# A change to a kernel

A Trainium2 kernel in Tile. Each change is traced through the code before it is run; then its result is given, and at the end why.

## The inputs

From the reference program:

~~~python
D_MODEL = 2048
BATCH = 1
SEQ = 256
DEPTH = 2
N_MEM = 256
N_MIXERS = 2
N_DIFF_LAYERS = (DEPTH + 1) // 2
N_MLA_LAYERS = DEPTH // 2
ROPE_THETA = 500000.0
Q_BLOCK = 128
EPS = 1e-6
DA_HEAD_DIM = 128
DA_HEADS = D_MODEL // (2 * DA_HEAD_DIM)
DA_ROT = DA_HEAD_DIM // 4
MLA_NOPE = 128
MLA_ROPE = 64
MLA_V = 128
MLA_HEADS = D_MODEL // MLA_V
MLA_Q_LORA = D_MODEL // 4
MLA_KV_LORA = D_MODEL // 4
CA_HEADS = 4
CA_HEAD_DIM = 128
D_FF = 4 * D_MODEL
kernel_name = "hybrid_diffattn_mla_memxattn_sqrelu"
_drawn_inputs = setup_inputs
def setup_inputs(seed: int = 0) -> dict:
    key = jax.random.key(seed)
    ks = jax.random.split(key, 22)
    D = D_MODEL
    return {
        "x": _normal(ks[0], (BATCH, SEQ, D), 1.0),
        "mem": _normal(ks[1], (BATCH, N_MEM, D), 1.0),
        "positions": jnp.broadcast_to(jnp.arange(SEQ, dtype=jnp.int32), (BATCH, SEQ)),
        "attn_norm": _gain(ks[2], (DEPTH, D)),
        "cross_norm": _gain(ks[3], (DEPTH, D)),
        "mlp_norm": _gain(ks[4], (DEPTH, D)),
        "mem_norm": _gain(ks[5], (D,)),
        "final_norm": _gain(ks[6], (D,)),
        "da_wqkv": _normal(ks[7], (N_DIFF_LAYERS, D, 3 * D), D ** -0.5),
        "da_lambda": _normal(ks[8], (N_DIFF_LAYERS, 4, DA_HEAD_DIM), 0.1),
        "da_subln": _gain(ks[9], (N_DIFF_LAYERS, 2 * DA_HEAD_DIM)),
        "da_wo": _normal(ks[10], (N_DIFF_LAYERS, D, D), D ** -0.5),
        "mla_wdown": _normal(ks[11], (N_MLA_LAYERS, D, MLA_Q_LORA + MLA_KV_LORA + MLA_ROPE), D ** -0.5),
        "mla_q_norm": _gain(ks[12], (N_MLA_LAYERS, MLA_Q_LORA)),
        "mla_kv_norm": _gain(ks[13], (N_MLA_LAYERS, MLA_KV_LORA)),
        "mla_wuq": _normal(ks[14], (N_MLA_LAYERS, MLA_Q_LORA, MLA_HEADS * (MLA_NOPE + MLA_ROPE)), MLA_Q_LORA ** -0.5),
        "mla_wukv": _normal(ks[15], (N_MLA_LAYERS, MLA_KV_LORA, MLA_HEADS * (MLA_NOPE + MLA_V)), MLA_KV_LORA ** -0.5),
        "mla_wo": _normal(ks[16], (N_MLA_LAYERS, MLA_HEADS * MLA_V, D), (MLA_HEADS * MLA_V) ** -0.5),
        "ca_wq": _normal(ks[17], (DEPTH, D, CA_HEADS * CA_HEAD_DIM), D ** -0.5),
        "ca_wkv": _normal(ks[18], (DEPTH, D, 2 * CA_HEADS * CA_HEAD_DIM), D ** -0.5),
        "ca_wo": _normal(ks[19], (DEPTH, CA_HEADS * CA_HEAD_DIM, D), (CA_HEADS * CA_HEAD_DIM) ** -0.5),
        "mlp_wup": _normal(ks[20], (DEPTH, D, D_FF), D ** -0.5),
        "mlp_wdown": _normal(ks[21], (DEPTH, D_FF, D), D_FF ** -0.5),
    }
def setup_inputs(seed=0):
    import zlib
    import numpy as np
    out = dict(_drawn_inputs(seed))
    spreads = {}
    factors = {'cross_norm': 8.0,
     'mlp_norm': 2.703,
     'mem_norm': 8.0,
     'final_norm': 2.789,
     'da_subln': 3.83,
     'mla_q_norm': 8.0,
     'mla_kv_norm': 8.0}
    for name, (base, spread) in spreads.items():
        noise = np.random.default_rng([zlib.crc32(name.encode()), seed]).standard_normal(out[name].shape)
        drawn = base * np.exp(spread * noise) if base else spread * noise
        out[name] = __import__('jax').numpy.asarray(drawn.astype(out[name].dtype))
    for name, factor in factors.items():
        out[name] = (out[name] * factor).astype(out[name].dtype)
    return out
~~~

## The kernel

This version passes the check below. Parts that the changes do not touch are left out, as marked.

~~~python
import math
from contextlib import ExitStack
import numpy as np
import concourse.bass as bass
import concourse.tile as tile
from concourse import mybir
from concourse._compat import with_exitstack
F32 = mybir.dt.float32
F32R = mybir.dt.float32r
I32 = mybir.dt.int32
AF = mybir.ActivationFunctionType
ALU = mybir.AluOpType
AX = mybir.AxisListType
P = 128
D = 2048
S = 256
NT = 2
# ... lines 18 to 23 stand in the diff
SC_MLA = 1.0 / math.sqrt(192)
SC_CA = 1.0 / math.sqrt(128)
DA_ROT, MLA_ROPE = 32, 64
NF = DA_ROT // 2 + MLA_ROPE // 2
G_ATTN, G_CROSS, G_MLP, G_MEM, G_Q, G_KV, G_SUB, NG = 0, 32, 64, 96, 112, 116, 120, 122
C_ID, C_MASK, C_FREQ, NC_ = 0, 128, 256, 256 + NF
@with_exitstack
def trunk(ctx, tc, x, xT, mem, memT, positions, gcols, gfinal, lam_vecs, consts, W, out):
    nc = tc.nc
    def pool(name, bufs, space=None):
# ... lines 34 to 40 stand in the diff
    small = pool("small", 6)
    ps_mm = pool("ps_mm", 4, bass.MemoryType.PSUM)
    ps_ax = pool("ps_ax", 4, bass.MemoryType.PSUM)
    serial = [0]
    def nm(s):
        serial[0] += 1
        return f"{s}_{serial[0]}"
    def unit():
        return units.tile([P, 2, 4, S], F32R, tag="unit", name=nm("unit"))
    def half_unit():
        return units.tile([P, 2, 2, S], F32R, tag="half", name=nm("half"), bufs=3)
# ... lines 52 to 57 stand in the diff
        tc.keep_in_program_order(nc.sync.dma_start(dst, src))
    stream = []
    def raw_tile():
        return wraw.tile([P, 4 * CH], F32, tag="raw", name=nm("raw"))
    def split_weights(src, width, pieces=2, loads=1):
        raw = raw_tile()
        n = 4 * width
        m = n // loads
        for i in range(loads):
            load(raw[:, i * m : (i + 1) * m], src[:, i * m : (i + 1) * m])
        m = n // pieces
        halves = []
        for i in range(pieces):
            at = i * m % (n // 2)
            if at == 0:
                halves.append([whalf.tile([P, 2 * CH], F32R, tag=tag, name=nm(tag)) for tag in ("whi", "wlo")])
# ... lines 74 to 79 left out
    ready = []
# ... lines 81 to 95 left out
    def matmul_chunk(acts, width=CH, turns=False):
        ps = [bank("mm") for _ in range(NT)]
        n = len(acts)
        def part(u, h, hi, lo, t):
            o = ps[t][:, :width]
            a = acts[u]
            for k in range(2):
                kk = 2 * h + k
                first = u == 0 and kk == 0
                last = u == n - 1 and kk == 3
                ah = a[:, 0, kk, t * P : (t + 1) * P]
# ... lines 107 to 133 stand in the diff
    maskr = keep.tile([P, P], F32R, name="maskr")
    mhalf = keep.tile([P, 1], F32, name="mhalf")
    nc.vector.memset(mhalf, -0.5)
    def split(dst, t, src):
        n = src.shape[1]
        hi = dst[:, 0, :n, t * P : (t + 1) * P]
        nc.scalar.copy(hi, src)
        nc.vector.tensor_tensor(dst[:, 1, :n, t * P : (t + 1) * P], src, f32(hi), ALU.subtract)
    def scaled(src, cols):
        tmp = work.tile([P, 4, P], F32, tag="xg", name=nm("xg"))
        nc.vector.tensor_tensor(tmp, src, cols.unsqueeze(2).broadcast_to([P, 4, P]), ALU.mult)
# ... lines 145 to 154 stand in the diff
            for i in (k, k + 1):
                raw, hi, gain = rows[:, i], dst[:, 0, i], g[:, gcol + 4 * u + i : gcol + 4 * u + i + 1]
                nc.scalar.activation(hi, raw, AF.Copy, scale=gain)
                nc.vector.scalar_tensor_tensor(dst[:, 1, i], raw, gain, f32(hi), ALU.mult, ALU.subtract)
        return dst
    def sum_squares(acc, src):
        junk = work.tile([P, CH], mybir.dt.bfloat16, tag="junk", name=nm("junk"), bufs=1)
        nc.scalar.activation(junk[:, : src.shape[1]], src, AF.Square, accum_out=acc)
    def rsqrt_mean(ss, n, count, extra=None):
        r = small.tile([P, 4], F32, tag="rs", name=nm("rs"))
        nc.vector.tensor_scalar(r[:, :n], ss, 1.0 / count, EPS, ALU.mult, ALU.add)
        nc.gpsimd.tensor_tensor(r[:, :n], r[:, :n], mhalf.broadcast_to([P, n]), ALU.pow)
        return r
    def row_norm(ss, count):
        tot = small.tile([P, 1], F32, tag="tot", name=nm("tot"))
        nc.vector.tensor_reduce(tot, ss, AX.X, ALU.add)
        return rsqrt_mean(tot, 1, count)
    def times(r, c, keep_name):
        o = small.tile([P, 1], F32, tag="times", name=nm(keep_name))
        nc.vector.tensor_scalar(o, r, c, None, ALU.mult)
        return o
    class Stream:
        def __init__(self, gcol):
            self.gcol = gcol
# ... lines 179 to 190 stand in the diff
    def add_residual(t, c, ps):
# ... lines 192 to 198 stand in the diff
        a, b = view[:, :, 0:half], view[:, :, half : 2 * half]
        c = cos.unsqueeze(1).broadcast_to([P, heads, half])
        s = sin.unsqueeze(1).broadcast_to([P, heads, half])
        m = [work.tile([P, heads, half], F32, tag=f"rope{i}", name=nm("rope"), padded_shape=[P, 4, 32], bufs=1) for i in range(2)]
        n = [work.tile([P, heads, half], F32, tag=f"rope{i + 2}", name=nm("rope"), padded_shape=[P, 4, 32], bufs=1) for i in range(2)]
        e = nc.gpsimd
        e.tensor_tensor(m[0], a, c, ALU.mult)
        e.tensor_tensor(m[1], b, s, ALU.mult)
        e.tensor_tensor(n[0], b, c, ALU.mult)
# ... lines 208 to 219 stand in the diff
        nc.scalar.activation(hi, ps, AF.Copy, scale=scale)
        nc.vector.scalar_tensor_tensor(lo, ps, scale, f32(hi), ALU.mult, ALU.subtract)
    def val(v, half, kb, lo, n):
        return v[:, half, 2 * kb : 2 * kb + 2, :].rearrange("p a b -> p (a b)")[:, lo : lo + n]
    def softmax(sb, n):
        w = CH // n
        nmax = small.tile([P, 4], F32, tag="nmax", name=nm("nmax"))
        ssum = small.tile([P, 4], F32, tag="ssum", name=nm("ssum"))
        pr = work.tile([P, CH], F32, tag="p", name=nm("p"), bufs=3)
        nc.vector.tensor_reduce(nmax[:, :n], sb.rearrange("p (n k) -> p n k", n=n), AX.X, ALU.max, negate=True)
        for i in range(n):
            nc.scalar.activation(
                pr[:, i * w : (i + 1) * w], sb[:, i * w : (i + 1) * w], AF.Exp,
                bias=nmax[:, i : i + 1], accum_out=ssum[:, i : i + 1],
            )
        rs = small.tile([P, 4], F32, tag="rsum", name=nm("rsum"))
        nc.vector.reciprocal(rs[:, :n], ssum[:, :n])
# ... lines 237 to 243 stand in the diff
        return o
    def scores(sb, blocks, nk, t, causal):
        m = len(blocks)
# ... lines 247 to 253 stand in the diff
                qs = slice(t * P, (t + 1) * P)
# ... lines 255 to 271 stand in the diff
                at = (2 * p - heads[0]) * nb
                src = pt[:, at : at + 2 * nb].rearrange("p (h b) q -> p h b q", b=nb)
# ... lines 274 to 335 stand in the diff
            r = rsqrt_mean(ss, 2, S)
            os = work.tile([P, CH], F32, tag="p", name=nm("os"), bufs=3)
            nc.vector.tensor_tensor(
# ... lines 339 to 345 stand in the diff
        plan.extend((name, 4 * c + g, CH) for c in range(4))
    plan_k("da_wqkv", 24)
    for gi in range(1, 4):
        plan_rows("da_wo", gi - 1)
        if gi < 3:
            plan_k("da_wqkv", 12, start=12 * (gi + 1))
    plan_k("ca_wkv0", 4)
    plan_rows("da_wo", 3)
    def plan_cross(l):
        plan_k(f"ca_wq{l}", 4)
# ... lines 356 to 366 stand in the diff
    plan_k("mla_wdown_end", 4, 320)
    def plan_mla(gi):
        plan.append(("mla_uq_rope", gi, 256))
        plan.append(("mla_uq", gi, CH))
        plan.append(("mla_ukv", 2 * gi, CH))
        plan.append(("mla_ukv", 2 * gi + 1, CH))
    plan_mla(0)
    plan_mla(1)
    for gi in range(1, 4):
        plan_rows("mla_wo", gi - 1)
        if gi < 3:
            plan_mla(gi + 1)
# ... lines 379 to 388 left out
    for _ in range(WARM):
        nc.tensor.matmul(idle, blank[:, :P], blank, start=True, stop=True)
    acts = []
# ... lines 392 to 398 left out
    cos = keep.tile([P, NT, NF], F32, name="cos")
    sin = keep.tile([P, NT, NF], F32, name="sin")
# ... lines 401 to 404 left out
    coef = keep.tile([P, 4], F32, name="coef")
# ... lines 406 to 414 left out
        norm.rstd = [row_norm(norm.ss[t], D)[:, 0:1] for t in range(NT)]
# ... lines 416 to 444 left out
    def mem_norm():
        for t in range(NT):
            ss = small.tile([P, 4], F32, tag="ss", name=nm("ss"))
            for c in range(4):
                mt = work.tile([P, CH], F32, tag="xg", name=nm("memrow"), padded_shape=[P, 4 * P])
                load(mt, mem[t * P : (t + 1) * P, c * CH : (c + 1) * CH])
                sum_squares(ss[:, c : c + 1], mt)
            r = row_norm(ss, D)
            k = keep.tile([P, 1], F32, name=nm("memr"))
            nc.vector.tensor_copy(k, r[:, 0:1])
            mem_rstd.append(k)
    def keep2(rs, scale, tag):
        o = []
        for t in range(NT):
            k = small.tile([P, 1], F32, tag=tag, name=nm(tag), bufs=4)
            nc.vector.tensor_scalar(k, rs[t], scale, None, ALU.mult)
# ... lines 461 to 467 stand in the diff
        return mk
    def mem_values(m):
        mv = unit()
        ps = matmul_chunk(m, turns=True)
        for t in range(NT):
            values(ps[t], t, mem_rstd[t], mv)
        return mv
    def project_out(acts_o, gcol):
        nxt = Stream(gcol)
# ... lines 477 to 482 left out
    def project_group(o, nxt=None, each=None):
        for c in range(4):
            ps = matmul_chunk([o])
            if each:
                each(c)
            for t in range(NT):
                add_residual(t, c, ps[t])
                if nxt:
                    nxt.feed(c, t, ps[t])
    def attention(project, attend, mid, gcol):
        held = project(0)
# ... lines 494 to 500 stand in the diff
            if gi < 3:
                held = project(gi + 1)
            mid(gi)
            last = o
        mk = mem_keys(m)
        nxt = Stream(gcol)
        project_group(last, nxt)
        return nxt, m, mk
# ... lines 509 to 520 stand in the diff
        rstd = keep2(norm.rstd, 1.0, "r1")
# ... lines 522 to 535 stand in the diff
                ps = matmul_chunk(hid[b], turns=nxt is not None and c == 3)
                for t in range(NT):
# ... lines 538 to 557 stand in the diff
                da_scales.append(keep2(norm.rstd, SC_DA, "rq"))
                da_scales.append(keep2(norm.rstd, 1.0, "r1"))
                tables()
            r = da_scales[i]
            for t in range(NT):
                heads_T(ps[t], t, r[t], dst, (cos[:, t, :hd], sin[:, t, :hd], 4, hd))
        ps = matmul_chunk(acts)
        for t in range(NT):
            values(ps[t], t, da_scales[1][t], v)
        return q, k, v
# ... lines 568 to 574 stand in the diff
    norm = mlp(0, norm, G_ATTN + 16)
# ... lines 576 to 645 stand in the diff
        return qr, q, k, v
    def attend_latent(held, o):
        qr, q, k, v = held
        attend4(
            lambda h, nk: [
# ... lines 651 to 657 stand in the diff
    down = mlp(1, norm, None)
    gf = f32(unit()).rearrange("p a b c -> p (a b c)")
    load(gf, gfinal)
    ss = [small.tile([P, 4], F32, tag="ss", name=nm("ss")) for _ in range(NT)]
    def finish(c, t, ps):
        cc = slice(c * CH, (c + 1) * CH)
        sum_squares(ss[t][:, c : c + 1], xs[t][:, cc])
        if c < 3:
            nc.gpsimd.tensor_tensor(xs[t][:, cc], xs[t][:, cc], gf[:, cc], ALU.mult)
            return
        r = row_norm(ss[t], D)
        for i in (3, 0, 1, 2):
            cc = slice(i * CH, (i + 1) * CH)
            y = xs[t][:, cc]
            if i == 3:
                nc.vector.scalar_tensor_tensor(y, y, r[:, 0:1], gf[:, cc], ALU.mult, ALU.mult)
            elif i == 2:
                nc.vector.tensor_scalar(y, y, r[:, 0:1], None, ALU.mult)
# ... lines 676 to 682 stand in the diff
    K, N = w.shape
    a = w.reshape(K // CH, 4, P, N // width, width)
# ... lines 685 to 691 stand in the diff
    x = f["x"][0]
    mem = f["mem"][0]
    a["x"] = np.ascontiguousarray(x)
    a["mem"] = np.ascontiguousarray(mem)
    a["xT"] = np.ascontiguousarray(x.T.reshape(16, P, S).transpose(1, 0, 2))
    a["memT"] = np.ascontiguousarray(mem.T.reshape(16, P, S).transpose(1, 0, 2))
    a["positions"] = np.ascontiguousarray(f["positions"][0].reshape(NT, P).T)
    gains = [f["attn_norm"], f["cross_norm"], f["mlp_norm"], f["mem_norm"], f["mla_q_norm"], f["mla_kv_norm"], f["da_subln"]]
    a["gcols"] = np.ascontiguousarray(np.concatenate([v.reshape(-1) for v in gains]).reshape(NG, P).T)
    a["gfinal"] = np.ascontiguousarray(np.broadcast_to(f["final_norm"][None, :], (P, D)))
    a["lam_vecs"] = np.ascontiguousarray(np.broadcast_to(f["da_lambda"][0][None], (P, 4, P)))
# ... lines 703 to 718 left out
    w["mla_uq"] = _pack(uq, (h[:, None] * 192 + d[None, :]).reshape(-1))
    w["mla_uq_rope"] = _pack(uq, (h[:, None] * 192 + 128 + d[None, :64]).reshape(-1), 256)
    kcols = (h[:, None] * 256 + d[None, :]).reshape(4, CH)
    w["mla_ukv"] = _pack(f["mla_wukv"][0], np.concatenate([np.concatenate([kcols[i], kcols[i] + P]) for i in range(4)]))
    w["mla_wo"] = _pack(f["mla_wo"][0])
    for l in range(2):
        w[f"ca_wq{l}"] = _pack(f["ca_wq"][l])
        w[f"ca_wkv{l}"] = _pack(f["ca_wkv"][l])
        w[f"ca_wo{l}"] = _pack(f["ca_wo"][l])
        w[f"mlp_wup{l}"] = _pack(f["mlp_wup"][l])
        w[f"mlp_wdown{l}"] = _pack_down(f["mlp_wdown"][l])
# ... lines 730 to 736 stand in the diff
        return nc.dram_tensor(f"in_{name}_dram", v.shape, mybir.dt.from_np(v.dtype), kind="ExternalInput").ap()
# ... lines 738 to 744 stand in the diff
    from concourse.bass_utils import run_bass_kernel_spmd
    nc, arrays = build(*_layout(inputs))
    r = run_bass_kernel_spmd(nc, [arrays], core_ids=[0])
    return r.results[0]["out_0_dram"].reshape(1, S, D)
~~~

## The check

Each version is built for the chip and then run in the instruction-level simulator with its race detector on. The run must end, and the outputs must be finite and agree with the reference within bounds. A version can fail by a data race, a semaphore race, a deadlock, NaN or inf, wrong values, a read of memory that it has not written, or a refusal by the build. The simulator fills memory that was never written with NaN and refuses most reads of bytes that still belong to an earlier tile. Tile gives a tile its slot at its first write; tiles of one tag take their slots in the order in which the code first writes them, while other ready work may be reordered; a deadlock over slots is found when the kernel is built.

## Change 1, to the kernel above

~~~diff
--- before.py
+++ after.py
@@ -18,6 +18,9 @@
 CH = 512
 EPS = 1e-6
 WARM = 16
+RAWS = 3
+MLP_BLOCKS = 4
+T_EV, T_TURN, T_ROT, T_SM, T_SQ, T_ADD, T_NORM = 2.6, 2.6, 9.0, 6.5, 4.4, 2.2, 4.5
 NEG = -1.0e30
 LAMBDA_INIT = 0.8 - 0.6 * math.exp(-0.3 * 0)
 SC_DA = 1.0 / math.sqrt(128)
@@ -34,7 +37,7 @@
         kw = {"space": space} if space else {}
         return ctx.enter_context(tc.tile_pool(name=name, bufs=bufs, **kw))
     keep = pool("keep", 1)
-    wraw = pool("wraw", 3)
+    wraw = pool("wraw", RAWS)
     whalf = pool("whalf", 4)
     units = pool("units", 10)
     work = pool("work", 2)
@@ -52,6 +55,74 @@
     def bank(tag="ax"):
         p = ps_mm if tag == "mm" else ps_ax
         return p.tile([P, CH], F32, tag=tag, name=nm(tag))
+    clock = [0.0]
+    side = []
+    free_banks = [4]
+    class Task:
+        def __init__(self, gen):
+            self.gen = gen
+            self.done = False
+            self.waits = None
+            self.ready = clock[0]
+            self.serial = serial[0]
+            side.append(self)
+            self.step()
+        def step(self):
+            try:
+                d = next(self.gen)
+            except StopIteration:
+                self.done = True
+                side.remove(self)
+                return
+            if isinstance(d, Task):
+                self.waits = d
+            else:
+                self.waits = None
+                self.ready = clock[0] + d
+        def due(self):
+            if self.waits is not None:
+                if not self.waits.done:
+                    return math.inf
+                self.waits = None
+                self.ready = clock[0]
+            return self.ready
+    def pump():
+        while True:
+            now = [t for t in side if t.due() <= clock[0]]
+            if not now:
+                return
+            min(now, key=lambda t: (t.ready, t.serial)).step()
+    def need(tasks):
+        for task in tasks:
+            while not task.done:
+                nxt = min(side, key=lambda t: (t.due(), t.serial))
+                clock[0] = max(clock[0], nxt.due())
+                nxt.step()
+    class Held:
+        def __init__(self, tile):
+            self.tile = tile
+            self.tasks = []
+        def run(self, gen):
+            self.tasks.append(Task(gen))
+            return self
+        def __getitem__(self, i):
+            return self.tile[i]
+    def side_bank():
+        while not free_banks[0]:
+            yield 0.5
+        free_banks[0] -= 1
+        return bank()
+    def give_back():
+        free_banks[0] += 1
+    def mmul(o, stationary, moving, start, stop):
+        n = 1
+        for d in moving.shape[1:]:
+            n *= d
+        clock[0] += max(0.11, n / 2400 + 0.0133)
+        return nc.tensor.matmul(o, stationary, moving, start=start, stop=stop)
+    def flip(o, src):
+        clock[0] += 0.109
+        nc.tensor.transpose(o, src, ident)
     def f32(ap):
         return ap.bitcast(F32)
     def load(dst, src):
@@ -107,27 +178,33 @@
                 al = a[:, 1, kk, t * P : (t + 1) * P]
                 wh = hi[:, k * width : (k + 1) * width]
                 wl = lo[:, k * width : (k + 1) * width]
-                nc.tensor.matmul(o, ah, wh, start=first, stop=False)
-                nc.tensor.matmul(o, ah, wl, start=False, stop=False)
-                nc.tensor.matmul(o, al, wh, start=False, stop=last)
+                mmul(o, ah, wh, first, False)
+                mmul(o, ah, wl, False, False)
+                mmul(o, al, wh, False, last)
+            pump()
+        def ready_unit(u):
+            need(acts[u].tasks)
         for u in range(n - 2 if turns else n):
             for h, (hi, lo) in enumerate(take()):
+                ready_unit(u)
                 for t in range(NT):
                     part(u, h, hi, lo, t)
         if turns:
             parts = [(u, h, *w) for u in (n - 2, n - 1) for h, w in enumerate(take())]
+            for u in (n - 2, n - 1):
+                ready_unit(u)
             for t in range(NT):
                 for p in parts:
                     part(*p, t)
         return ps
     def mm3(o, sh, sl, mh, ml, start, stop):
-        nc.tensor.matmul(o, sh, mh, start=start, stop=False)
-        nc.tensor.matmul(o, sh, ml, start=False, stop=False)
-        nc.tensor.matmul(o, sl, mh, start=False, stop=stop)
+        mmul(o, sh, mh, start, False)
+        mmul(o, sh, ml, False, False)
+        mmul(o, sl, mh, False, stop)
     const = keep.tile([P, NC_], F32, name="const")
     g = keep.tile([P, NG], F32, name="g")
     pos = keep.tile([P, NT], I32, name="pos")
-    lamv = work.tile([P, 4, P], F32, tag="ev", name="lamv", bufs=3)
+    lamv = work.tile([P, 4, P], F32, tag="ev", name="lamv", bufs=6)
     xs = [keep.tile([P, D], F32, name=f"x{t}") for t in range(NT)]
     ident = const[:, C_ID : C_ID + P]
     identr = keep.tile([P, P], F32R, name="identr")
@@ -145,10 +222,10 @@
         return tmp
     def transpose4(src, pt):
         for k in range(4):
-            nc.tensor.transpose(pt[:, k * P : (k + 1) * P], src[:, k * P : (k + 1) * P], ident)
+            flip(pt[:, k * P : (k + 1) * P], src[:, k * P : (k + 1) * P])
         return pt.rearrange("p (k t) -> p k t", k=4)
     def given_unit(src, u, gcol):
-        dst = unit()
+        dst = Held(unit())
         rows = raw_tile().rearrange("p (k t) -> p k t", t=S)
         for k in (0, 2):
             load(rows[:, k : k + 2], src[:, 4 * u + k : 4 * u + k + 2, :])
@@ -179,12 +256,16 @@
             self.units = {}
             self.ss = [small.tile([P, 4], F32, tag="ss", name=nm("ss")) for _ in range(NT)]
         def feed(self, c, t, ps):
+            if c not in self.units:
+                self.units[c] = Held(unit())
             xc = xs[t][:, c * CH : (c + 1) * CH]
-            if c not in self.units:
-                self.units[c] = unit()
-            pt = transpose4(xc, ps)
-            split(self.units[c], t, scaled(pt, g[:, self.gcol + 4 * c : self.gcol + 4 * c + 4]))
-            sum_squares(self.ss[t][:, c : c + 1], xc)
+            def task():
+                sum_squares(self.ss[t][:, c : c + 1], xc)
+                yield T_ADD
+                pt = transpose4(xc, ps)
+                split(self.units[c], t, scaled(pt, g[:, self.gcol + 4 * c : self.gcol + 4 * c + 4]))
+                yield T_TURN
+            self.units[c].run(task())
         def done(self):
             self.rstd = [row_norm(self.ss[t], D)[:, 0:1] for t in range(NT)]
             return [self.units[c] for c in range(4)]
@@ -192,7 +273,7 @@
         xc = xs[t][:, c * CH : (c + 1) * CH]
         nc.vector.tensor_tensor(xc, xc, ps, ALU.add)
     def evacuate(ps, scale):
-        e = work.tile([P, CH], F32, tag="ev", name=nm("ev"), bufs=3)
+        e = work.tile([P, CH], F32, tag="ev", name=nm("ev"), bufs=6)
         nc.scalar.activation(e[:, : ps.shape[1]], ps, AF.Copy, scale=scale)
         return e
     def rope(view, cos, sin, heads, half):
@@ -208,12 +289,21 @@
         e.tensor_tensor(n[1], a, s, ALU.mult)
         e.tensor_tensor(a, m[0], m[1], ALU.subtract)
         e.tensor_tensor(b, n[0], n[1], ALU.add)
-    def heads_T(ps, t, scale, dst, rot=None):
-        e = evacuate(ps, scale)
-        if rot:
-            cos, sin, heads, half = rot
-            rope(e.rearrange("p (h d) -> p h d", h=heads), cos, sin, heads, half)
-        split(dst, t, transpose4(e, ps))
+    def heads_T(ps, t, scale, dst, rot=None, spare=False):
+        def task():
+            e = evacuate(ps, scale)
+            if rot:
+                cos, sin, heads, half = rot
+                rope(e.rearrange("p (h d) -> p h d", h=heads), cos, sin, heads, half)
+            yield T_ROT if rot else T_EV
+            b = ps
+            if spare:
+                b = yield from side_bank()
+            split(dst, t, transpose4(e, b))
+            if spare:
+                give_back()
+            yield T_TURN
+        dst.run(task())
     def values(ps, t, scale, dst):
         hi = dst[:, 0, 2 * t : 2 * t + 2, :].rearrange("p a b -> p (a b)")
         lo = dst[:, 1, 2 * t : 2 * t + 2, :].rearrange("p a b -> p (a b)")
@@ -237,7 +327,7 @@
         return pr, rs
     def prob_T(src, n, pt):
         for i in range(n):
-            nc.tensor.transpose(pt[:, i * P : (i + 1) * P], src[:, i * P : (i + 1) * P], ident)
+            flip(pt[:, i * P : (i + 1) * P], src[:, i * P : (i + 1) * P])
         o = work.tile([P, 2, CH], F32R, tag="pT", name=nm("pT"), padded_shape=[P, 2, 4 * S])
         nc.scalar.copy(o[:, 0, : n * P], pt[:, : n * P])
         nc.vector.tensor_tensor(o[:, 1, : n * P], pt[:, : n * P], f32(o[:, 0, : n * P]), ALU.subtract)
@@ -247,7 +337,7 @@
         view = sb[:, : m * nk].rearrange("p (m k) -> p m k", m=m)
         masked = causal and nk == P
         if masked:
-            nc.tensor.matmul(view, identr, maskr.unsqueeze(1).broadcast_to([P, m, P]), start=True, stop=False)
+            mmul(view, identr, maskr.unsqueeze(1).broadcast_to([P, m, P]), True, False)
         for b, pairs in enumerate(blocks):
             n = len(pairs)
             for i, (q, qi, mh, ml) in enumerate(pairs):
@@ -255,17 +345,18 @@
                 end = b == m - 1 if masked else not causal
                 mm3(view[:, b], q[:, 0, qi, qs], q[:, 1, qi, qs], mh, ml, i == 0 and not masked, i == n - 1 and end)
             if causal and not masked:
-                nc.tensor.matmul(view[:, b, t * P :], identr, maskr, start=False, stop=True)
-    def attend4(score_pairs, v, dst, causal):
+                mmul(view[:, b, t * P :], identr, maskr, False, True)
+    def attend4(score_pairs, inputs, v, dst, causal):
         pTs = [work.tile([P, 2, 2, 2, S], F32R, tag="pT", name=nm("pT")) for _ in range(2)]
         def probs(t, heads, nk):
-            sb = bank()
+            sb = yield from side_bank()
             scores(sb, [score_pairs(h, nk) for h in heads], nk, t, causal)
             pr, rs = softmax(sb, len(heads))
             nc.vector.tensor_tensor(
                 pr.rearrange("p (h k) -> p h k", k=nk), pr.rearrange("p (h k) -> p h k", k=nk),
                 rs[:, : len(heads)].unsqueeze(2).broadcast_to([P, len(heads), nk]), ALU.mult,
             )
+            yield T_SM
             pt = transpose4(pr, sb)
             nb = nk // P
             for p in range(heads[0] // 2, heads[-1] // 2 + 1):
@@ -274,62 +365,95 @@
                 hi = pTs[p][:, 0, :, :nb, t * P : (t + 1) * P]
                 nc.scalar.copy(hi, src)
                 nc.vector.tensor_tensor(pTs[p][:, 1, :, :nb, t * P : (t + 1) * P], src, f32(hi), ALU.subtract)
-        if causal:
-            probs(0, range(4), P)
-        for p in range(2):
-            for t in range(1 if causal else 0, NT):
-                probs(t, range(2 * p, 2 * p + 2), S)
-        if callable(v):
-            v = v()
-        pos_ = [bank() for _ in range(2)]
-        def weighted(p, i, kb):
+            give_back()
+            yield T_TURN
+        def weighted(po, p, i, kb, passes, first, last):
+            vt = v() if callable(v) else v
             q = slice(kb * P if causal else 0, S)
-            o = pos_[p][:, i * S : (i + 1) * S][:, q]
-            col = (2 * p + i) * P
-            mm3(
-                o, val(v, 0, kb, col, P), val(v, 1, kb, col, P),
-                pTs[p][:, 0, i, kb, q], pTs[p][:, 1, i, kb, q],
-                kb == 0 and (causal or i == 0), kb == 1 and (causal or i == 1),
-            )
-        if not causal:
-            for h in range(4):
-                weighted(h // 2, h % 2, 0)
-        for p in range(2):
-            po = pos_[p]
-            for i in range(2):
-                for kb in (0, 1) if causal else (1,):
-                    weighted(p, i, kb)
+            o = po[:, i * S : (i + 1) * S][:, q]
+            for j, (sv, sp) in enumerate(passes):
+                mmul(
+                    o, val(vt, sv, kb, (2 * p + i) * P, P), pTs[p][:, sp, i, kb, q],
+                    first and j == 0, last and j == len(passes) - 1,
+                )
+        def result(p, po):
             hi = dst[:, 0, 2 * p : 2 * p + 2, :]
             src = po.rearrange("p (h q) -> p h q", h=2)
             nc.scalar.copy(hi, src)
             nc.vector.tensor_tensor(dst[:, 1, 2 * p : 2 * p + 2, :], src, f32(hi), ALU.subtract)
+        PASSES = ((0, 0), (0, 1), (1, 0))
+        def task():
+            for i in inputs:
+                yield i
+            blocks = []
+            if causal:
+                blocks.append(Task(probs(0, range(4), P)))
+                yield 2.7
+            for p in range(2):
+                for t in range(1 if causal else 0, NT):
+                    blocks.append(Task(probs(t, range(2 * p, 2 * p + 2), S)))
+                    yield 1.3
+            for b in blocks:
+                yield b
+            if causal:
+                for p in range(2):
+                    po = yield from side_bank()
+                    for i in range(2):
+                        for kb in range(2):
+                            weighted(po, p, i, kb, PASSES, kb == 0, kb == 1)
+                    result(p, po)
+                    give_back()
+                    yield 1.3
+            else:
+                pos_ = []
+                for p in range(2):
+                    pos_.append((yield from side_bank()))
+                while not v():
+                    yield 0.5
+                for kb, passes in ((0, PASSES), (1, PASSES[:2]), (1, PASSES[2:])):
+                    for p in range(2):
+                        for i in range(2):
+                            weighted(pos_[p], p, i, kb, passes, kb == 0 and i == 0, passes == PASSES[2:] and i == 1)
+                for p in range(2):
+                    result(p, pos_[p])
+                    give_back()
+            yield T_TURN
+        dst.run(task())
     def attend_diff(q, k, v, dst, coef, subcols):
-        for t in range(NT):
-            po = bank()
+        def block(t, heads, out):
             nk = (t + 1) * P
-            for heads in ([(0, 1)] if t == 0 else [(0,), (1,)]):
-                sb = bank()
-                comps = [s for h in heads for s in (2 * h, 2 * h + 1)]
-                scores(sb, [[(q, s, k[:, 0, s, :nk], k[:, 1, s, :nk])] for s in comps], nk, t, True)
-                n = 2 * len(heads)
-                pr, rs = softmax(sb, n)
-                nc.vector.tensor_tensor(rs[:, :n], rs[:, :n], coef[:, :n], ALU.mult)
-                a = work.tile([P, S], F32, tag="a", name=nm("a"))
-                for i in range(len(heads)):
-                    p0 = pr[:, 2 * i * nk : (2 * i + 1) * nk]
-                    p1 = pr[:, (2 * i + 1) * nk : (2 * i + 2) * nk]
-                    ai = a[:, i * nk : (i + 1) * nk]
-                    nc.vector.tensor_scalar(ai, p1, rs[:, 2 * i + 1 : 2 * i + 2], None, ALU.mult)
-                    nc.vector.scalar_tensor_tensor(ai, p0, rs[:, 2 * i : 2 * i + 1], ai, ALU.mult, ALU.add)
-                pT = prob_T(a, 2, sb)
-                nb = nk // P
-                for i, h in enumerate(heads):
-                    for kb in range(nb):
-                        blk = slice((i * nb + kb) * P, (i * nb + kb + 1) * P)
-                        mm3(
-                            po[:, h * S : (h + 1) * S], pT[:, 0, blk], pT[:, 1, blk],
-                            val(v, 0, kb, h * S, S), val(v, 1, kb, h * S, S), kb == 0, kb == nb - 1,
-                        )
+            sb = yield from side_bank()
+            comps = [s for h in heads for s in (2 * h, 2 * h + 1)]
+            scores(sb, [[(q, s, k[:, 0, s, :nk], k[:, 1, s, :nk])] for s in comps], nk, t, True)
+            n = 2 * len(heads)
+            pr, rs = softmax(sb, n)
+            nc.vector.tensor_tensor(rs[:, :n], rs[:, :n], coef[:, :n], ALU.mult)
+            a = work.tile([P, S], F32, tag="a", name=nm("a"))
+            for i in range(len(heads)):
+                p0 = pr[:, 2 * i * nk : (2 * i + 1) * nk]
+                p1 = pr[:, (2 * i + 1) * nk : (2 * i + 2) * nk]
+                ai = a[:, i * nk : (i + 1) * nk]
+                nc.vector.tensor_scalar(ai, p1, rs[:, 2 * i + 1 : 2 * i + 2], None, ALU.mult)
+                nc.vector.scalar_tensor_tensor(ai, p0, rs[:, 2 * i : 2 * i + 1], ai, ALU.mult, ALU.add)
+            yield T_SM + 1
+            pT = prob_T(a, 2, sb)
+            give_back()
+            yield T_TURN
+            if not out:
+                out.append((yield from side_bank()))
+            po = out[0]
+            nb = nk // P
+            for i, h in enumerate(heads):
+                for kb in range(nb):
+                    blk = slice((i * nb + kb) * P, (i * nb + kb + 1) * P)
+                    mm3(
+                        po[:, h * S : (h + 1) * S], pT[:, 0, blk], pT[:, 1, blk],
+                        val(v, 0, kb, h * S, S), val(v, 1, kb, h * S, S), kb == 0, kb == nb - 1,
+                    )
+        def normed(t, blocks, out):
+            for b in blocks:
+                yield b
+            po = out[0]
             ss = small.tile([P, 2], F32, tag="ss2", name=nm("ss2"))
             for h in range(2):
                 sum_squares(ss[:, h : h + 1], po[:, h * S : (h + 1) * S])
@@ -339,7 +463,23 @@
                 os.rearrange("p (h d) -> p h d", h=2), po.rearrange("p (h d) -> p h d", h=2),
                 r[:, 0:2].unsqueeze(2).broadcast_to([P, 2, S]), ALU.mult,
             )
+            yield T_NORM
             split(dst, t, scaled(transpose4(os, po), subcols))
+            give_back()
+            yield T_TURN
+        def task():
+            for i in q.tasks + k.tasks:
+                yield i
+            out = [[], []]
+            b0 = Task(block(0, (0, 1), out[0]))
+            yield 4.0
+            b1 = Task(block(1, (0,), out[1]))
+            n0 = Task(normed(0, [b0], out[0]))
+            yield 4.0
+            b2 = Task(block(1, (1,), out[1]))
+            yield Task(normed(1, [b1, b2], out[1]))
+            yield n0
+        dst.run(task())
     def plan_k(name, n, width=CH, start=0):
         plan.extend((name, start + i, width) for i in range(n))
     def plan_rows(name, g):
@@ -356,11 +496,9 @@
         plan_k(f"ca_wkv{l}", 4, start=4)
         plan_k(f"ca_wo{l}", 4)
     def plan_mlp(l):
-        for b in range(9):
-            if b < 8:
-                plan_k(f"mlp_wup{l}", 8, start=8 * b)
-            if b >= 1:
-                plan_k(f"mlp_wdown{l}", 8, start=8 * (b - 1))
+        for b in range(MLP_BLOCKS):
+            plan_k(f"mlp_wup{l}", 16, start=16 * b)
+            plan_k(f"mlp_wdown{l}", 16, start=16 * b)
     plan_cross(0)
     plan_mlp(0)
     plan_k("mla_wdown", 8, 3 * P)
@@ -461,7 +599,7 @@
             o.append(k)
         return o
     def mem_keys(m):
-        mk = unit()
+        mk = Held(unit())
         ps = matmul_chunk(m)
         for t in range(NT):
             heads_T(ps[t], t, mem_rstd[t], mk)
@@ -494,7 +632,7 @@
         last = None
         m = []
         for gi in range(4):
-            o = unit()
+            o = Held(unit())
             attend(held, o)
             if last is not None:
                 project_group(last, each=(lambda c: m.append(given_unit(memT, c, G_MEM))) if gi == 3 else None)
@@ -509,12 +647,17 @@
     def cross(l, norm, m, mk):
         a = norm.done()
         rq = keep2(norm.rstd, SC_CA, "rq")
-        q = unit()
+        q = Held(unit())
         ps = matmul_chunk(a)
         for t in range(NT):
             heads_T(ps[t], t, rq[t], q)
-        o = unit()
-        attend4(lambda h, nk: [(q, h, mk[:, 0, h, :], mk[:, 1, h, :])], lambda: mem_values(m), o, False)
+        o = Held(unit())
+        mv = []
+        attend4(
+            lambda h, nk: [(q, h, mk[:, 0, h, :], mk[:, 1, h, :])], q.tasks + mk.tasks,
+            lambda: mv[0] if mv else None, o, False,
+        )
+        mv.append(mem_values(m))
         return project_out([o], G_MLP + 16 * l)
     def mlp(l, norm, gnext):
         a = norm.done()
@@ -522,14 +665,18 @@
         hid = {}
         def up(b):
             hid[b] = []
-            for c in range(2):
-                dst = unit()
+            for c in range(4):
+                dst = Held(unit())
                 ps = matmul_chunk(a)
+                def task(t, ps, dst):
+                    r = work.tile([P, CH], F32, tag="ev", name=nm("ev"), bufs=6)
+                    nc.scalar.activation(r, ps, AF.Relu, scale=rstd[t])
+                    nc.gpsimd.tensor_tensor(r, r, r, ALU.mult)
+                    yield T_SQ
+                    split(dst, t, transpose4(r, ps))
+                    yield T_TURN
                 for t in range(NT):
-                    r = work.tile([P, CH], F32, tag="ev", name=nm("ev"), bufs=3)
-                    nc.scalar.activation(r, ps[t], AF.Relu, scale=rstd[t])
-                    nc.gpsimd.tensor_tensor(r, r, r, ALU.mult)
-                    split(dst, t, transpose4(r, ps[t]))
+                    dst.run(task(t, ps[t], dst))
                 hid[b].append(dst)
         def down(b, nxt=None):
             for c in range(4):
@@ -538,20 +685,20 @@
                     add_residual(t, c, ps[t])
                     if nxt is not None:
                         nxt(c, t, ps[t])
-        up(0)
-        for b in range(1, 8):
+        for b in range(MLP_BLOCKS):
             up(b)
-            down(b - 1)
+            if b < MLP_BLOCKS - 1:
+                down(b)
         if gnext is None:
             return down
         nxt = Stream(gnext)
-        down(7, nxt.feed)
+        down(b, nxt.feed)
         return nxt
     da_scales = []
     hooks[2] = first_norm
     hd = DA_ROT // 2
     def project_diff(gi):
-        q, k, v = unit(), unit(), unit()
+        q, k, v = Held(unit()), Held(unit()), unit()
         for i, dst in enumerate((q, k)):
             ps = matmul_chunk(acts)
             if not da_scales:
@@ -568,7 +715,7 @@
     norm, m, mk = attention(
         project_diff,
         lambda h, o: attend_diff(*h, o, coef, gsub),
-        lambda gi: mem_norm() if gi == 2 else None,
+        lambda gi: mem_norm() if gi == 1 else None,
         G_CROSS,
     )
     norm = cross(0, norm, m, mk)
@@ -576,70 +723,87 @@
     acts = norm.done()
     rk = keep2(norm.rstd, 1.0, "r1")
     hm = MLA_ROPE // 2
-    krope = half_unit()
+    krope = Held(half_unit())
     LAT = 3 * P
     def latent_piece(es, at, ps, lo, n):
         for t in range(NT):
             nc.scalar.activation(es[t][:, at : at + n], ps[t][:, lo : lo + n], AF.Copy, scale=rk[t])
-    def latent(es, banks, gcol):
-        dst = unit()
+    def latent(es, gcol):
+        dst = Held(unit())
         rs = []
+        def task(t):
+            yield T_EV
+            b = yield from side_bank()
+            split(dst, t, scaled(transpose4(es[t], b), g[:, gcol : gcol + 4]))
+            give_back()
+            yield T_TURN
         for t in range(NT):
             ss = small.tile([P, 1], F32, tag="ssl", name=nm("ssl"))
             sum_squares(ss, es[t])
             rs.append(rsqrt_mean(ss, 1, CH)[:, 0:1])
-            split(dst, t, scaled(transpose4(es[t], banks[t]), g[:, gcol : gcol + 4]))
+            dst.run(task(t))
         return dst, rs
     def latent_rows():
-        return [work.tile([P, CH], F32, tag=tag, name=nm("lat"), bufs=3) for tag in ("ev", "p")]
+        return [work.tile([P, CH], F32, tag="ev", name=nm("lat"), bufs=6) for _ in range(NT)]
     eq, ekv = latent_rows(), latent_rows()
     ps = matmul_chunk(acts, LAT)
     latent_piece(eq, 0, ps, 0, LAT)
     ps = matmul_chunk(acts, LAT)
     latent_piece(eq, LAT, ps, 0, CH - LAT)
     latent_piece(ekv, 0, ps, CH - LAT, 2 * LAT - CH)
-    cq, rs = latent(eq, ps, G_Q)
+    cq, rs = latent(eq, G_Q)
     rq = keep2(rs, SC_MLA, "rq")
     ps = matmul_chunk(acts, 320)
     latent_piece(ekv, 2 * LAT - CH, ps, 0, 2 * P)
-    kr_banks = [bank() for _ in range(NT)]
     ropes = []
     for t in range(NT):
-        e = work.tile([P, 4, P], F32, tag="xg", name=nm("kr"))
+        e = work.tile([P, 2, P], F32, tag="kr", name=nm("kr"))
         nc.vector.memset(e, 0.0)
         nc.scalar.activation(e[:, 0, 0:64], ps[t][:, 2 * P : 2 * P + 64], AF.Copy, scale=rk[t])
         ropes.append(e)
-    ckv, rs = latent(ekv, ps, G_KV)
+    ckv, rs = latent(ekv, G_KV)
     rkv = keep2(rs, 1.0, "rkv")
     def shared_key():
         for t in range(NT):
             e = ropes[t]
             rope(e[:, 0:1, 0:64], cos[:, t, hd:], sin[:, t, hd:], 1, hm)
             nc.vector.tensor_copy(e[:, 1, 64:128], e[:, 0, 0:64])
-            pt = kr_banks[t]
+        yield T_ROT
+        b = yield from side_bank()
+        for t in range(NT):
+            pt = b[:, 2 * t * P : 2 * (t + 1) * P]
             for i in range(2):
-                nc.tensor.transpose(pt[:, i * P : (i + 1) * P], e[:, i, :], ident)
-            split(krope, t, pt[:, : 2 * P].rearrange("p (k t) -> p k t", k=2))
+                flip(pt[:, i * P : (i + 1) * P], ropes[t][:, i, :])
+            split(krope, t, pt.rearrange("p (k t) -> p k t", k=2))
+        give_back()
+        yield T_TURN
     def project_latent(gi):
-        qr, q, k, v = half_unit(), unit(), unit(), unit()
-        pr = matmul_chunk([cq], 256)
-        turned = []
-        for t in range(NT):
-            e = evacuate(pr[t][:, :256], rq[t])
-            rope(e[:, :256].rearrange("p (h d) -> p h d", h=4), cos[:, t, hd:], sin[:, t, hd:], 4, hm)
-            turned.append(e)
+        qr, q, k, v = Held(half_unit()), Held(unit()), Held(unit()), unit()
+        ps = matmul_chunk([cq], 256)
+        def rotated(ps):
+            es = []
+            for t in range(NT):
+                e = evacuate(ps[t][:, :256], rq[t])
+                rope(e[:, :256].rearrange("p (h d) -> p h d", h=4), cos[:, t, hd:], sin[:, t, hd:], 4, hm)
+                es.append(e)
+            yield T_ROT
+            b = yield from side_bank()
+            for t in range(NT):
+                pt = b[:, 2 * t * P : 2 * (t + 1) * P]
+                for i in range(2):
+                    flip(pt[:, i * P : (i + 1) * P], es[t][:, i * P : (i + 1) * P])
+                split(qr, t, pt.rearrange("p (k t) -> p k t", k=2))
+            give_back()
+            yield T_TURN
+        qr.run(rotated(ps))
         ps = matmul_chunk([cq])
-        for t in range(NT):
-            heads_T(ps[t], t, rq[t], q)
+        if gi == 0:
+            krope.run(shared_key())
+        for t in range(NT):
+            heads_T(ps[t], t, rq[t], q, spare=True)
         ps = matmul_chunk([ckv])
         for t in range(NT):
-            for i in range(2):
-                nc.tensor.transpose(pr[t][:, i * P : (i + 1) * P], turned[t][:, i * P : (i + 1) * P], ident)
-            split(qr, t, pr[t][:, : 2 * P].rearrange("p (k t) -> p k t", k=2))
-        if gi == 0:
-            shared_key()
-        for t in range(NT):
-            heads_T(ps[t], t, rkv[t], k)
+            heads_T(ps[t], t, rkv[t], k, spare=True)
         ps = matmul_chunk([ckv])
         for t in range(NT):
             values(ps[t], t, rkv[t], v)
@@ -651,7 +815,7 @@
                 (q, h, k[:, 0, h, :nk], k[:, 1, h, :nk]),
                 (qr, h // 2, krope[:, 0, h % 2, :nk], krope[:, 1, h % 2, :nk]),
             ],
-            v, o, True,
+            qr.tasks + q.tasks + k.tasks + krope.tasks, v, o, True,
         )
     norm, m, mk = attention(project_latent, attend_latent, lambda gi: None, G_CROSS + 16)
     norm = cross(1, norm, m, mk)
@@ -676,7 +840,7 @@
             else:
                 nc.scalar.activation(y, y, AF.Copy, scale=r[:, 0:1])
             nc.sync.dma_start(out[t * P : (t + 1) * P, cc], y)
-    down(7, finish)
+    down(MLP_BLOCKS - 1, finish)
 def _pack(w, cols=None, width=CH):
     if cols is not None:
         w = w[:, cols]
@@ -685,7 +849,7 @@
     a = a.transpose(3, 0, 2, 1, 4)
     return np.ascontiguousarray(a).reshape(-1, P, 4 * width)
 def _pack_down(w):
-    return np.concatenate([_pack(w[b * 1024 : (b + 1) * 1024]) for b in range(8)])
+    return np.concatenate([_pack(b) for b in np.split(w, MLP_BLOCKS)])
 def _layout(i):
     f = {k: np.asarray(v) for k, v in i.items()}
     a = {}
@@ -730,7 +894,7 @@
     return a, w
 def build(a, w):
     import concourse.bacc as bacc
-    nc = bacc.Bacc("TRN2", target_bir_lowering=False, num_devices=1)
+    nc = bacc.Bacc("TRN2", target_bir_lowering=False, num_devices=1, dynamic_dma_scratch_size=1024)
     arrays = {}
     def dram(name, v):
         arrays[f"in_{name}_dram"] = v
@@ -738,7 +902,7 @@
     args = [dram(k, a[k]) for k in ("x", "xT", "mem", "memT", "positions", "gcols", "gfinal", "lam_vecs", "consts")]
     weights = {k: dram(k, v) for k, v in w.items()}
     o = nc.dram_tensor("out_0_dram", (S, D), F32, kind="ExternalOutput").ap()
-    with tile.TileContext(nc, schedule_with_timeline_sim=True) as tc:
+    with tile.TileContext(nc, schedule_with_timeline_sim=True) as tc, tc.manual_schedule(engines={mybir.EngineType.PE}):
         trunk(tc, *args, weights, o)
     return nc, arrays
 def kernel(**inputs):
~~~

### Trace

**Step 1. Hunks in order.**
- Constants: `RAWS = 3`, `MLP_BLOCKS = 4`, and the T_ estimates.
- Pools: `wraw` stays at 3 slots.
- `clock`, `side`, `Task`, `pump`, `need`, `Held`, `side_bank`, `mmul`, `flip`: generators choose where PE code is emitted. `free_banks` is 4, for tag `ax`.
- `matmul_chunk`: `need` before a unit is read, `pump()` after each part. `mm3` uses `mmul`.
- Tag `ev` goes from 3 to 6 slots.
- `feed`, `heads_T`, `attend4`, `attend_diff` and `up` become tasks. Units are wrapped in `Held`.
- MLP: 4 blocks of 4 units, with a new plan and packing.
- `mem_norm` moves from gi 2 to gi 1.
- MLA: latents, `krope` and `qr` use side banks; new tag `kr`.
- Build: DMA scratch 1024 and `manual_schedule` for PE.

**Step 2. Does each task read only emitted writes?** `Task.__init__` ends with `self.step()`, so the first segment runs at once. In `feed` that segment is `sum_squares`, so `row_norm` in `done` has its four columns. The later transposes read `xc`, and the next residual add to it comes only after a matmul that needed those units. `attend4` runs `for i in inputs: yield i` before any scores, and `krope.run(shared_key())` precedes the gi 0 attend, so `krope.tasks` is filled. `v` is written by `values` before `project` returns. In cross, `mv.append(mem_values(m))` follows the writes, and the task loops on `while not v()`. `matmul_chunk` calls `ready_unit(u)` before `part`, and for both last units with `turns`. Closures take `c`, `t`, `ps` and `dst` as parameters, so no loop variable goes stale.

**Step 3. PE is now in code order. Can a chunk wait on an `mm` bank whose freeing transpose comes later?** There are 4 banks, 2 per chunk, so chunk k+2 needs chunk k's transposes emitted first. A 512-wide matmul counts 512/2400+0.0133 = 0.227 us, a part 6 of them (1.36 us), a unit 4 parts (5.44 us).
- Diff q, k: 4 units, 21.8 us, against `T_ROT` 9.0. Emitted during chunk k+1.
- `up`: 21.8 us against `T_SQ` 4.4.
- `project_group`: one unit, 5.44 us, against `T_ADD` 2.2. Due at the pump at 2.72.
- `mk`: 2.6 against the following 5.44.
- Cross q: 2.6 against the 21.8 of `mem_values`.
- MLA chunks are short: 24*0.12 = 2.88 us for the rope chunk, while `T_ROT` is 9. Here `rotated` and `spare=True` evacuate immediately and transpose into a side bank, so no PE instruction holds the `mm` bank.

No chunk precedes the transposes that free its bank.

**Step 4. Side banks.** Could four holders starve one another? In `probs`, `sb` is returned after its transposes without asking for another. In `attend_diff`, `give_back()` stands before `out.append(...)`; the worst case is sb1, sb2, out0, out1, which is 4. Cross holds two banks while it waits for `mv`, but `mem_values` reads `m`, whose task lists are empty, so the wait ends. Could blocks b1 and b2 both find `out` empty? Only if b1 suspends inside `side_bank`; b1 starts about 4 us earlier and has just returned `sb`, so a bank is there.

**Step 5. `unit` slots, 10.**
- Diff, gi 0 to 1: acts 4, q0 k0 v0, o0, q1, k1 make 10, and v1 would be the eleventh. v1 is written after three 21.8 us chunks, about 65 us. `attend_diff` is emitted in roughly 25 to 30 us (starts 4 apart, 7.5, 2.6, 4.5), so q0, k0, v0 have their last reads earlier in PE order.
- gi 3: q, k, v, o3, o2 and m 4 make 9. Then m 4, mk, o3 and nxt 4 make exactly 10; q, k, v have gone because `project_group(last, nxt)` needs o3 first.
- MLA middle: cq, ckv, two sets of q k v, one o: 9. The older o was consumed before `project(gi + 1)`.
- MLP: a 4, hid 4, then 2 new; the third new unit waits for `down(b)`, emitted before `up(b + 1)`.
- Tail: the `gf` load may precede hid[3][3]; a 4, hid 4, gf make 9.

`half`: krope, qr(gi), qr(gi+1) are 3 of 3.

**Step 6. Smaller tags.** `p` has 3 slots and cross starts 4 `probs`. The fourth softmax waits for pr1, freed by block 1's transposes; PE reaches them because scores 4 writes only `sb`. `a` has 2 slots for three blocks, and the third waits on transposes that need nothing from it. `pT`: block 2's copy waits for block 0's products, emitted earlier than block 2's own. `ev`: eq 2 and ekv 2, then rotated 2, is 6; eq is transposed during the 14 us third chunk, ekv within the 2.88 us rope chunk, then rotated, q and k give at most 6. `kr`: two tiles, never reused. `mem_norm` loads wait on `xg` tiles whose users are already emitted.

**Step 7. Accumulation flags.** Noncausal `weighted`: `kb == 0 and i == 0` starts each bank once; i=1 finds its columns' bits clear and overwrites, later passes add. The Trainium skill's PSUM page states this idiom for groups in disjoint columns. Causal groups finish i=0 before i=1 starts, so the second clear touches only bits of finished columns. Passes (0,0),(0,1),(1,0) equal the three of `mm3`.

**Step 8. Plan, packing, indices.** `up` takes 4*4 = 16 entries, start 16b; `_pack` puts columns outermost, so these are columns 2048b onward. `np.split` gives 2048 rows, 4*4 = 16 entries per block, matching `down`. `MLP_BLOCKS - 1` is the last block. Latent columns: eq 384+128, ekv 256+256, all 512 written before `sum_squares`. `krope` and `qr` use bank columns 0:256 and 256:512 of one 512-wide bank.

**Step 9. Space.** `ev` adds 3*2048 and `kr` 2*1024, 8192 bytes. The scratch falls from 16 KiB to 1 KiB if 16 KiB was the default, freeing 15360. The full total cannot be formed; visible large tiles come to about 209 KiB of 223.

**Step 10. Unprinted lines.** `take`, `first_norm` and the filling of `acts` are left out; the last decides whether those units are `Held`. `given_unit` does return one.

**Step 11. Weighing.** No certain fault appears. The riskiest new access is the first write of v1 with ten units ahead of it, closed by attention being emitted well inside three 21.8 us chunks. Next is PE order against `mm` banks, closed by the delays in Step 3. What remains is a slot cycle through unseen code. The forecast is a pass.

Verdict before the run: it passes the check (chance of passing: 80 in 100).

### Result

The version passed the check.

## Why change 1 passed

A near version deadlocked:

~~~text
DeadlockException: Deadlock detected!
Tile xg_1756_9833 (needed by I-9834, InstTensorTensor from kernel.py::221) is waiting for a slot of tag 'xg' of pool 'work' (bufs=2); all of that tag's slots are held by kr_1733_9765, kr_1734_9768.
Tile whi_1772_9874 (needed by I-9876, InstTensorCopy from kernel.py::147) is waiting for a slot of tag 'whi' of pool 'whalf' (bufs=4); all of that tag's slots are held by whi_1729_9731, whi_1731_9735, whi_1751_9796, whi_1753_9800.
Tile raw_1817_10067 (needed by I-10068, InstDMACopy from kernel.py::129) is waiting for a slot of tag 'raw' of pool 'wraw' (bufs=3); all of that tag's slots are held by raw_1771_9872, raw_1788_9934, raw_1800_9997.
[cut]
~~~

From that version to this one:

~~~diff
--- before.py
+++ after.py
@@ -758,5 +758,5 @@
     ropes = []
     for t in range(NT):
-        e = work.tile([P, 4, P], F32, tag="xg", name=nm("kr"))
+        e = work.tile([P, 2, P], F32, tag="kr", name=nm("kr"))
         nc.vector.memset(e, 0.0)
         nc.scalar.activation(e[:, 0, 0:64], ps[t][:, 2 * P : 2 * P + 64], AF.Copy, scale=rk[t])
~~~

The easiest place to break is the pair of rotary-key tiles in MLA. `ropes` is written before `ckv, rs = latent(ekv, G_KV)`, and each tile lives until `flip(pt[:, i * P : (i + 1) * P], ropes[t][:, i, :])` in `shared_key`. The version passes because they have their own slots: `tag="kr"`, two tiles for the work pool's two buffers.

In the near version they take tag `xg`, and the message shows both its slots held by `kr_1733_9765` and `kr_1734_9768`. The waiting InstTensorTensor, at line 221, is the one in `scaled`: the hunk heads put its `return tmp` at line 222. The only `scaled` call emitted between the writes of the `kr` tiles and their `flip`s is the one in the `ekv` latent task. PE keeps code order under `tc.manual_schedule`. The first `matmul_chunk([ckv])` needs that latent, while the `flip`s that would free the tiles come later: `T_ROT` is 9.0 against a 5.44 us chunk plus about 1.3 us of transposes. That closes the cycle. The `whi` and `raw` waits are likely weights queued behind the stalled matmul. The rule, slots freed only after the last read while PE order is fixed, comes from the code and the message.

The earlier kernel also put these tiles in `xg`. Its PE order was not manual, so likely the transposes could move ahead.

On a chip. No chip run of this version is shown, and a pass in the simulator leaves that open.

The trace in hindsight. The forecast was right. One printed step is false, without effect on the verdict: Step 4 gives sb1, sb2, out0 and out1 as the worst case. A block of `attend_diff` takes the bank of `out` only after its own `give_back()`, so out1 is never held together with both sb1 and sb2, and the worst case is three banks. Step 6 came nearest to the deciding point: "`kr`: two tiles, never reused" recounts correctly, but it did not ask what sharing `xg` with the latent's `scaled` tile would do. The risk the near version shows was therefore closed by a true line without its reason, and Step 11 named v1 and the `mm` banks instead. Recounted: 5.44 us per unit, 2.88 us for the rope chunk, 9 units in MLA, and large tiles of 214016 bytes, or 209 KiB. The result settles the doubts over a slot cycle and over space. Step 10 rested on left-out lines (`take`, `first_norm`, the filling of `acts`), and Step 9 on an assumed 16 KiB default.

To carry over. When a change fixes PE order and delays a tile's last PE read, list every later tile of its tag that earlier PE work needs; if the long-lived tiles can hold all that tag's slots, the build finds a deadlock.
